# A change to a kernel

A Trainium2 kernel in raw Bass. Each change is traced through the code before it is run; then its result is given, and at the end why.

## The inputs

From the reference program:

~~~python
D_MODEL = 1024
BATCH = 1
SEQ = 512
DEPTH = 2
MLA_HEADS = 8
MLA_NOPE = 64
MLA_ROPE = 32
MLA_V = 64
Q_LORA = 256
KV_LORA = 256
DIFF_HEADS = 4
DIFF_D = 64
D_FF = 4 * D_MODEL
MLA_WIDTH = MLA_HEADS * MLA_V
DIFF_WIDTH = DIFF_HEADS * 2 * DIFF_D
D_MIX = MLA_WIDTH + DIFF_WIDTH
OFF_CQ = 0
OFF_CKV = OFF_CQ + Q_LORA
OFF_KR = OFF_CKV + KV_LORA
OFF_DQ = OFF_KR + MLA_ROPE
OFF_DK = OFF_DQ + DIFF_HEADS * 2 * DIFF_D
OFF_DV = OFF_DK + DIFF_HEADS * 2 * DIFF_D
P_IN = OFF_DV + DIFF_HEADS * 2 * DIFF_D
Q_BLOCK = 128
ROPE_THETA = 10000.0
EPS = 1e-6
SUBLN_EPS = 1e-5
kernel_name = "hybrid_mla_diffattn_alibi_encoder"
_drawn_inputs = setup_inputs
def setup_inputs(seed: int = 0) -> dict:
    key = jax.random.key(seed)
    ks = jax.random.split(key, 18)
    f32 = jnp.float32
    L = DEPTH
    def w(k, shape, fan_in):
        return jax.random.normal(k, shape, f32) * (fan_in ** -0.5)
    def gain(k, shape):
        return 1.0 + 0.01 * jax.random.normal(k, shape, f32)
    return {
        "x": jax.random.normal(ks[0], (BATCH, SEQ, D_MODEL), f32),
        "w_in": w(ks[1], (L, D_MODEL, P_IN), D_MODEL),
        "g_mix": gain(ks[2], (L, D_MODEL)),
        "g_q": gain(ks[3], (L, Q_LORA)),
        "g_kv": gain(ks[4], (L, KV_LORA)),
        "w_uq": w(ks[5], (L, Q_LORA, MLA_HEADS * (MLA_NOPE + MLA_ROPE)), Q_LORA),
        "w_ukv": w(ks[6], (L, KV_LORA, MLA_HEADS * (MLA_NOPE + MLA_V)), KV_LORA),
        "lam_q1": 0.1 * jax.random.normal(ks[7], (L, DIFF_D), f32),
        "lam_k1": 0.1 * jax.random.normal(ks[8], (L, DIFF_D), f32),
        "lam_q2": 0.1 * jax.random.normal(ks[9], (L, DIFF_D), f32),
        "lam_k2": 0.1 * jax.random.normal(ks[10], (L, DIFF_D), f32),
        "g_sub": gain(ks[11], (L, 2 * DIFF_D)),
        "w_out": w(ks[12], (L, D_MIX, D_MODEL), D_MIX),
        "g_mlp": gain(ks[13], (L, D_MODEL)),
        "w_up": w(ks[14], (L, D_MODEL, D_FF), D_MODEL),
        "w_down": w(ks[15], (L, D_FF, D_MODEL), D_FF),
        "g_final": gain(ks[16], (D_MODEL,)),
    }
def setup_inputs(seed=0):
    import zlib
    import numpy as np
    out = dict(_drawn_inputs(seed))
    spreads = {}
    factors = {'g_mix': 5.301,
     'g_q': 8.0,
     'g_kv': 8.0,
     'lam_q2': 4.606,
     'g_sub': 26.975,
     'g_mlp': 5.051,
     'g_final': 32.244}
    for name, (base, spread) in spreads.items():
        noise = np.random.default_rng([zlib.crc32(name.encode()), seed]).standard_normal(out[name].shape)
        drawn = base * np.exp(spread * noise) if base else spread * noise
        out[name] = __import__('jax').numpy.asarray(drawn.astype(out[name].dtype))
    for name, factor in factors.items():
        out[name] = (out[name] * factor).astype(out[name].dtype)
    return out
~~~

## The kernel

This version passes the check below. Parts that the changes do not touch are left out, as marked.

~~~python
import math
from contextlib import ExitStack
import concourse.bass as bass
from concourse import mybir
F32 = mybir.dt.float32
F32R = mybir.dt.float32r
ALU = mybir.AluOpType
ACT = mybir.ActivationFunctionType
AX_X = mybir.AxisListType.X
P = 128
SEQ, D_MODEL, DEPTH = 512, 1024, 2
KD = D_MODEL // P
TT = SEQ // P
MLA_HEADS, NOPE, ROPE, MLA_V = 8, 64, 32, 64
LORA = 256
KC = LORA // P
DIFF_HEADS, DIFF_D = 4, 64
D_FF = 4 * D_MODEL
QK = NOPE + ROPE
DIFF_W = DIFF_HEADS * 2 * DIFF_D
OFF_CQ, OFF_CKV, OFF_KR = 0, LORA, 2 * LORA
OFF_DQ = OFF_KR + ROPE
OFF_DK = OFF_DQ + DIFF_W
OFF_DV = OFF_DK + DIFF_W
P_IN = OFF_DV + DIFF_W
EPS, SUBLN_EPS = 1e-6, 1e-5
ROPE_THETA = 10000.0
FC = 4
CHUNKS = D_FF // (FC * P)
BLK = 1024
# ... lines 31 to 36 left out
G_MIX, G_MLP = 0, DEPTH * KD
# ... lines 38 to 40 left out
G_SUB = G_KV + DEPTH * KC
G_ROWS = G_SUB + DEPTH
# ... lines 43 to 46 left out
LATENT_USES = ["cq0", "cq1", "ckv0", "ckv1", "kr"]
HEAD_USES = [f"{d}{g}" for g in range(DIFF_HEADS) for d in ("dk", "dq")]
# ... lines 49 to 54 left out
        for use in (f"dk{g}", f"dq{g}"):
# ... lines 56 to 58 left out
    for use, n in (("q0", 9), ("kp0", 11), ("v0", 12), ("v1", 13), ("q1", 15), ("v2", 16), ("v3", 18)):
# ... lines 60 to 79 left out
HALVES = list(range(KD // 2, KD)) + list(range(KD // 2))
# ... lines 81 to 90 left out
USES = EARLY_USES + OUTM_USES + MLP_USES
USE = {u: k for k, u in enumerate(USES)}
BANK = {}
# ... lines 94 to 96 left out
        BANK[u] = banks[k % len(banks)]
NTH = {}
BANK_USES = [0] * 4
# ... lines 100 to 102 left out
MISC = ["mix_c", "mix_b", "q_c", "q_b", "kv_c", "kv_b"]
# ... lines 104 to 106 left out
MISC_AT = {m: k for k, m in enumerate(MISC)}
BLOCKS = [(u, 0) for u in LATENT_USES] + [("dv", b) for b in range(TT)] + [(u, 0) for u in HEAD_USES]
# ... lines 109 to 112 left out
BLOCK_AT = {b: k for k, b in enumerate(BLOCKS)}
NBLK = len(BLOCKS)
STAGES = 2
RING = 4
SLOTS = RING + 1
OUTD_AT, OUTM_AT = BLOCK_AT[("outd", 0)], BLOCK_AT[("outm", 2)]
SLOT = [b % RING if b < OUTD_AT else
# ... lines 120 to 122 left out
STAGE = [b % STAGES for b in range(NBLK)]
assert (NBLK - OUTM_AT) % RING == 0
assert SLOT[BLOCK_AT[("ukv", 0)]] == RING - 1
def previous(b, slots=SLOT):
    before = [a for a in range(b) if slots[a] == slots[b]]
    if before:
        return before[-1]
    return max(a for a in range(NBLK) if slots[a] == slots[b]) - NBLK
CHAIN = 3
def trunk(nc, x, w_in, g_mix, g_q, g_kv, w_uq, w_ukv, lam_q1, lam_k1, lam_q2, lam_k2,
# ... lines 133 to 141 left out
    u_hi = place("u_hi", [P, KD, SEQ], F32R)
# ... lines 143 to 157 left out
    xin = place("xin", [P, TT, D_MODEL], F32, region)
# ... lines 159 to 162 left out
    stage = place("stage", [P, STAGES, BLK], F32)
    w_at = at_byte[0]
    w_hi = place("w_hi", [P, SLOTS, BLK], F32R)
# ... lines 166 to 179 left out
    ident = place("ident", [P, P], F32)
# ... lines 181 to 185 left out
    g_rows = place("g_rows", [P, P], F32, region + 16 * kb)
    g_cols = place("g_cols", [P, G_ROWS], F32)
    gsl = place("gsl", [P, DEPTH], F32)
    lam_r = place("lam_r", [4, 2, DIFF_D], F32, region + 17 * kb)
    lam_s = place("lam_s", [4, 4], F32)
    lam_b = place("lam_b", [P, DEPTH], F32)
    nmx = place("nmx", [P, 6], F32)
    rsum = place("rsum", [P, 6], F32)
    coefs = place("coefs", [P, 6], F32)
    tabq = consts[:, C_TABQ:C_TABQ + SEQ]
    tabk = consts[:, C_TABK:C_TABK + SEQ]
    sign = consts[0:4, C_SIGN:C_SIGN + DEPTH]
# ... lines 198 to 203 stand in the diff
            sem = ctx.enter_context(nc.semaphore(name))
            per_layer[id(sem)] = per
            counters.append(sem)
            return sem
        def once(name):
            return ctx.enter_context(nc.semaphore(name))
        stage_full = [once(f"stage_full{s}") for s in range(STAGES)]
        w_hi_made, w_lo_made = counter("w_hi_made", NBLK), counter("w_lo_made", NBLK)
        proj_done = counter("proj_done", len(USES))
        bank_free = [counter(f"bank{b}_free", BANK_USES[b]) for b in range(4)]
        misc_done, misc_free = counter("misc_done", len(MISC)), counter("misc_free", len(MISC))
        u_hi_made, u_lo_made = counter("u_hi_made", 2 * KD), counter("u_lo_made", 2 * KD)
        sq_ready, ss_acc = counter("sq_ready", 2 * KD + 2 * KC), counter("ss_acc", 2 * KD + 2 * KC)
# ... lines 217 to 222 left out
        v_hi_made, k_hi_made = counter("v_hi_made", TT), counter("k_hi_made", MLA_HEADS)
        q_hi_made, q_lo_made = (counter(n, MLA_HEADS) for n in ("q_hi_made", "q_lo_made"))
        sc_done, sc_free = (counter(n, 2 * DSTEPS + MSTEPS) for n in ("sc_done", "sc_free"))
        mx_ready, e_ready = counter("mx_ready", MSTEPS), counter("e_ready", 2 * DSTEPS)
        coef_ready, t1_ready, w_ready = counter("coef_ready", STEPS), counter("t1_ready", DSTEPS), counter("w_ready", DSTEPS)
        p_ready = counter("p_ready", MSTEPS)
        tr_done, pt_hi_made, pt_lo_made = (counter(n, STEPS) for n in ("tr_done", "pt_hi_made", "pt_lo_made"))
        o_half = counter("o_half", MLA_HEADS)
        o_hi_made, o_lo_made = counter("o_hi_made", KD), counter("o_lo_made", KD)
        hid_f, hid_hi_made, hid_lo_made = (counter(n, CHUNKS * FC) for n in ("hid_f", "hid_hi_made", "hid_lo_made"))
        chain_done = counter("chain_done", CHAIN)
# ... lines 234 to 239 stand in the diff
            return (l + 1) * per_layer[id(sem)] + k
        def freed(use):
            return bank_free[BANK[use]]
        def read_out(l, use):
            return freed(use), val(freed(use), l, NTH[use] + 1)
        def taken(l, use):
            return freed(use), val(freed(use), l, NTH[use])
        def stream_ready(l, j):
            return read_out(l - 1, f"down{CHUNKS - 1}_{j}")
        def block_used(l, b):
            if b < 0:
                l, b = l - 1, b + NBLK
            name, i = BLOCKS[b]
            if name == "dv":
                return dv_done, val(dv_done, l, i + 1)
            use = name
            if name in ("uq", "ukv"):
                use = LAST_Q
            elif name in ("outd", "outm"):
                use = f"{name}{2 * i + 1}"
            elif name.startswith("up"):
                use = f"{name}_{i}"
            elif name.startswith("down"):
                use = f"{name}_{2 * i + 1}"
            return proj_done, val(proj_done, l, USE[use] + 1)
        def staged(l, b):
            s = STAGE[b]
            return stage_full[s], (l * STAGE.count(s) + STAGE[:b].count(s) + 1) * 16
# ... lines 268 to 281 left out
        def u_low(k):
            return u_lo[:, (k + KD // 2) % KD, :]
        def layers(eng):
            return range(DEPTH)
        def cols(tile, base, l, per=1):
            return tile[:, bass.ds(l * per + base, 1)]
        def block_parts(b):
# ... lines 289 to 294 left out
            if name == "uq":
                hi = lambda t, s: t[:, s, :].rearrange("p (h c) -> p h c", h=MLA_HEADS)
                st = lambda s: stage[:, s, 0:MLA_HEADS * QK].rearrange("p (h c) -> p h c", h=MLA_HEADS)
                half = ROPE // 2
                return hi, st, [(0, 0, QK), (QK, NOPE + half, half), (QK + half, NOPE, half)]
            if name == "ukv":
                hi = lambda t, s: t[:, s, :].rearrange("p (a h c) -> p h a c", a=2, h=MLA_HEADS)
                st = lambda s: stage[:, s, :].rearrange("p (h a c) -> p h a c", a=2, h=MLA_HEADS)
                return hi, st, [(0, 0, 2)]
            hi = lambda t, s: t[:, s:s + 1, :]
            st = lambda s: stage[:, s:s + 1, :]
            return hi, st, [(0, 0, BLK)]
# ... lines 307 to 353 stand in the diff
                sp.dma_start(out[0, tt * P:(tt + 1) * P, :], yout[:, tt, :]).then_inc(y_out, 16)
            sp.wait_ge(y_out, 16 * TT)
        @block.gpsimd
        def _(pool):
            nc.gpsimd.memset(ident[:, :], 0.0).then_inc(consts_made, 1)
            nc.gpsimd.memset(ones[:, :], 1.0).then_inc(consts_made, 1)
            nc.gpsimd.memset(mhalf[:, :], -0.5).then_inc(consts_made, 1)
            pool.wait_ge(consts_made, 3)
            nc.gpsimd.affine_select(out=ident[:, :], in_=ident[:, :], compare_op=ALU.not_equal, fill=1.0,
                                    base=0, pattern=[[-1, P]], channel_multiplier=1).then_inc(consts_made, 1)
# ... lines 364 to 369 stand in the diff
            def t1(l, i):
                pool.wait_ge(coef_ready, val(coef_ready, l, i + 1))
                t = 2 * (i % 3) + 1
                nc.gpsimd.tensor_scalar(e_slot(t), e_slot(t), coefs[:, t:t + 1], cols(lam_b, 0, l), ALU.mult, ALU.mult
                                        ).then_inc(t1_ready, 1)
            def normalise(l, i):
                pool.wait_ge(coef_ready, val(coef_ready, l, DSTEPS + i + 1))
                t = p_slot(i)
                nc.gpsimd.tensor_scalar(e_t[:, t, :], e_t[:, t, :], coefs[:, t:t + 1], 1.0, ALU.mult, ALU.mult
# ... lines 379 to 395 left out
        def _(act):
            for w, r0, n in ((g_mix, G_MIX, DEPTH * KD), (g_mlp, G_MLP, DEPTH * KD), (g_q, G_Q, DEPTH * KC),
                             (g_kv, G_KV, DEPTH * KC), (g_sub, G_SUB, DEPTH)):
                act.dma_start(g_rows[r0:r0 + n, :], w.rearrange("l (t p) -> (l t) p", p=P)).then_inc(g_in, 16)
            act.dma_start(g_rows[G_FINAL:G_FINAL + KD, :], g_final.rearrange("(t p) -> t p", p=P)).then_inc(g_in, 16)
            def split(l, b):
                s, r = SLOT[b], STAGE[b]
                act.wait_ge(*staged(l, b))
                act.wait_ge(*block_used(l, previous(b)))
                hi, st, parts = block_parts(b)
                for d, f, n in parts:
                    last = nc.scalar.activation(hi(w_hi, s)[:, :, d:d + n], st(r)[:, :, f:f + n], ACT.Copy)
                last.then_inc(w_hi_made, 1)
            def square(l, n, src):
                act.wait_ge(ss_acc, val(ss_acc, l, n - 1))
                nc.scalar.activation(tmp_s[:, n % 2, :], src, ACT.Square).then_inc(sq_ready, 1)
# ... lines 412 to 425 left out
            def hi_pt(l, n):
                act.wait_ge(tr_done, val(tr_done, l, n + 1))
                if n % TT == 0:
                    g = n // TT
                    act.wait_ge(misc_done, val(misc_done, l, MISC_AT[f"pv{g - 1}"] + 1 if g else 0))
                q = n % TT
                nc.scalar.activation(pt_hi[:, :, q * P:(q + 1) * P], TR_BANKS[n % 2].rearrange("p (k c) -> p k c", k=TT),
                                     ACT.Copy).then_inc(pt_hi_made, 1)
            def gen(l, use):
# ... lines 435 to 440 left out
                elif use[0] == "v":
                    tt = int(use[1:])
                    act.wait_ge(proj_done, val(proj_done, l, USE[use] + 1))
                    nc.scalar.activation(v_pack[:, tt, :, 0, :], bank[BANK[use]].rearrange("p (h c) -> p h c", h=MLA_HEADS),
                                         ACT.Copy).then_inc(v_hi_made, 1)
                elif use[0] == "k":
                    j = int(use[2:])
                    act.wait_ge(proj_done, val(proj_done, l, USE[use] + 1))
                    act.wait_ge(sc_done, val(sc_done, l, 2 * DSTEPS + TT * (2 * j - 2) if j else 2 * (DSTEPS - TT)))
                    if j == 1:
                        act.wait_ge(misc_done, val(misc_done, l, MISC_AT[f"pv{DIFF_HEADS - 1}"] + 1))
# ... lines 452 to 455 left out
                elif use[0] == "q":
# ... lines 457 to 459 left out
                    nc.scalar.activation(q_tile(hd)[0], tmp_y[:, 0, :], ACT.Copy).then_inc(q_hi_made, 1)
            def pv_out(l, g):
                act.wait_ge(misc_done, val(misc_done, l, MISC_AT[f"pv{g}"] + 1))
                if g < DIFF_HEADS:
                    act.wait_ge(o_lo_made, val(o_lo_made, l, g))
                    nc.scalar.activation(tmp_s[:, 0, :], MISC_BANK[:, :], ACT.Copy)
                    nc.scalar.activation(tmp_s[:, 1, :], MISC_BANK[:, :], ACT.Square).then_inc(misc_free, 1)
                else:
                    act.wait_ge(misc_free, val(misc_free, l, MISC_AT[f"pv{g}"]))
                    nc.scalar.activation(tmp_s[0:MLA_V, 1, :], MISC_BANK[MLA_V:P, :], ACT.Copy).then_inc(o_half, 1)
            def o_split(l, n, t):
                if n < DIFF_HEADS:
                    act.wait_ge(misc_free, val(misc_free, l, MISC_AT[f"sub{n}_b"] + 1))
# ... lines 473 to 484 stand in the diff
                    square(l, j, h[:, j, :])
                    nc.scalar.activation(gh[:, j, :], h[:, j, :], ACT.Copy, scale=g_cols[:, G_FINAL + j:G_FINAL + j + 1]
                                         ).then_inc(gh_made, 1)
                    return
                if j == 0:
                    act.wait_ge(proj_done, val(proj_done, l - 1, USE[f"up{CHUNKS - 1}_{FC - 1}"] + 1))
# ... lines 491 to 506 stand in the diff
                                             ).then_inc(kr_half, 1)
                    elif use != "ckv1":
                        act.wait_ge(*read_out(l, use))
                        square(l, KD + k, e_t[:, k, :])
                for b in range(TT):
                    split(l, BLOCK_AT[("dv", b)] + RING)
                    if b == 0:
                        act.wait_ge(*read_out(l, "ckv1"))
                        square(l, KD + 3, e_t[:, 3, :])
                    if b in (2, 3):
                        for i in (0, 1) if b == 2 else (2, 3):
                            act.wait_ge(c_ready, val(c_ready, l, i + 1))
                            nc.scalar.activation(c_hi[:, i, :], e_t[:, i, :], ACT.Copy).then_inc(c_hi_made, 1)
# ... lines 520 to 525 left out
                for n in range(STEPS + 5):
# ... lines 527 to 539 left out
                    if n in (DSTEPS - 4, DSTEPS + 3):
                        for p in (0, 1) if n == DSTEPS - 4 else (2, 3):
                            act.wait_ge(kr_ready, val(kr_ready, l, 2))
                            act.wait_ge(sc_done, val(sc_done, l, 2 * (DSTEPS - TT)))
                            if p >= 2:
                                act.wait_ge(misc_done, val(misc_done, l, MISC_AT[f"pv{DIFF_HEADS - 1}"] + 1))
# ... lines 546 to 602 left out
        def _(dve):
# ... lines 604 to 608 left out
            def split(l, b):
                s, r = SLOT[b], STAGE[b]
                dve.wait_ge(w_hi_made, val(w_hi_made, l, b + 1))
                if BLOCKS[b][0] == "kr":
                    dve.wait_ge(*block_used(l, previous(b)))
                hi, st, parts = block_parts(b)
                for d, f, n in parts:
                    dst = (hi(w_hi, s)[:, :, 2 * ROPE + d:2 * ROPE + d + n] if BLOCKS[b][0] == "kr"
                           else hi(w_lo, s)[:, :, d:d + n])
                    last = nc.vector.tensor_tensor(dst, st(r)[:, :, f:f + n],
                                                   hi(w_hi, s)[:, :, d:d + n].bitcast(F32), ALU.subtract)
                last.then_inc(w_lo_made, 1)
            def add_square(l, n, first):
                dve.wait_ge(sq_ready, val(sq_ready, l, n + 1))
                if first:
                    nc.vector.tensor_copy(ss[:, :], tmp_s[:, n % 2, :]).then_inc(ss_acc, 1)
                else:
                    dve.wait_ge(ss_acc, val(ss_acc, l, n))
                    nc.vector.tensor_tensor(ss[:, :], ss[:, :], tmp_s[:, n % 2, :], ALU.add).then_inc(ss_acc, 1)
# ... lines 628 to 669 left out
            def gen(l, use):
# ... lines 671 to 681 left out
                elif use[0] == "o":
                    j = int(use[4:])
                    dve.wait_ge(sq_ready, val(sq_ready, l, j + 1))
                    nc.vector.tensor_tensor(h[:, j, :], h[:, j, :], b[:, :], ALU.add).then_inc(freed(use), 1)
                elif use[0] == "q":
                    dve.wait_ge(d_lo_made, val(d_lo_made, l, 2 * DIFF_HEADS))
                    dve.wait_ge(q_lo_made, val(q_lo_made, l, int(use[1:])))
                    nc.vector.tensor_tensor(tmp_y[:, 0, :], b[:, :], tabq, ALU.mult).then_inc(freed(use), 1)
            def gen_low(l, use):
                b = bank[BANK[use]]
                if use[0] == "d":
# ... lines 693 to 695 left out
                    nc.vector.tensor_tensor(lo, tmp_y[:, i % 2, :], hi.bitcast(F32), ALU.subtract).then_inc(d_lo_made, 1)
                    split(l, BLOCK_AT[(use, 0)] + RING)
                elif use[0] == "v":
                    tt = int(use[1:])
                    dve.wait_ge(v_hi_made, val(v_hi_made, l, tt + 1))
                    nc.vector.tensor_tensor(v_pack[:, tt, :, 1, :], b.rearrange("p (h c) -> p h c", h=MLA_HEADS),
                                            v_pack[:, tt, :, 0, :].bitcast(F32), ALU.subtract).then_inc(freed(use), 1)
                elif use[0] == "k":
                    j = int(use[2:])
                    for p in range(2):
                        dve.wait_ge(k_hi_made, val(k_hi_made, l, 2 * j + p + 1))
                        s = 2 * (j % 2) + p
                        last = nc.vector.tensor_tensor(k_pack[0:NOPE, s, 1, :], b[p * NOPE:(p + 1) * NOPE, :],
                                                       k_pack[0:NOPE, s, 0, :].bitcast(F32), ALU.subtract)
                    last.then_inc(freed(use), 1)
# ... lines 711 to 719 left out
            def pv_out(l, g):
                hd = g - DIFF_HEADS
                p = (hd % 2) * MLA_V
                dve.wait_ge(o_half, val(o_half, l, hd + 1))
                dve.wait_ge(o_lo_made, val(o_lo_made, l, DIFF_HEADS + hd // 2))
                nc.vector.tensor_tensor(tmp_s[p:p + MLA_V, 0, :], MISC_BANK[0:MLA_V, :], tmp_s[0:MLA_V, 1, :], ALU.add
                                        ).then_inc(misc_free, 1)
            def stream_low(l, k, j):
                dve.wait_ge(u_hi_made, val(u_hi_made, l, KD + k + 1))
# ... lines 729 to 745 stand in the diff
                    nc.vector.scalar_tensor_tensor(out=u_low(j), in0=h[:, j, :], scalar=cols(g_cols, G_MIX + j, l, KD),
# ... lines 747 to 759 stand in the diff
                    b = bank[BANK[use]]
                    dve.wait_ge(proj_done, val(proj_done, l, USE[use] + 1))
                    if use != "kr":
                        nc.vector.tensor_tensor(e_t[:, k, :], b[:, :], rb[:, :], ALU.mult).then_inc(freed(use), 1)
                        if use == "cq1":
                            add_square(l, KD, True)
                            add_square(l, KD + 1, False)
                    else:
                        if l == 0:
                            dve.wait_ge(c_in, 16)
                            dve.wait_ge(lam_e, 2)
                            nc.vector.tensor_scalar(lam_s[:, 2:2 + DEPTH], sign, lam_s[:, 1:2], None, ALU.mult
                                                    ).then_inc(lam_m, 1)
                        link(l, nc.vector.tensor_tensor(ck[0:2 * ROPE, :], tabk[0:2 * ROPE, :], rb[0:2 * ROPE, :], ALU.mult))
                        dve.wait_ge(kr_half, val(kr_half, l, 1))
                        nc.vector.tensor_tensor(krf[0:2 * ROPE, :], b[0:2 * ROPE, :], krf[0:2 * ROPE, :], ALU.add
                                                ).then_inc(freed(use), 1)
                        dve.wait_ge(*read_out(l, use))
                        link(l, nc.vector.tensor_tensor(krf[0:2 * ROPE, :], krf[0:2 * ROPE, :], ck[0:2 * ROPE, :], ALU.mult))
                        link(l, nc.vector.tensor_copy(ck[0:ROPE, :], krf[ROPE:2 * ROPE, :]))
                        nc.vector.tensor_tensor(krf[NOPE:QK, :], krf[0:ROPE, :], ck[0:ROPE, :], ALU.add
# ... lines 781 to 787 stand in the diff
                        stat_col(l, MISC_AT["q_c"], LORA, EPS)
                        add_square(l, KD + 2, True)
                        add_square(l, KD + 3, False)
                    if b == 1:
                        stat_row(l, MISC_AT["q_b"], rb_c[:, :])
                        for t in range(KC):
                            nc.vector.scalar_tensor_tensor(out=e_t[:, t, :], in0=e_t[:, t, :],
                                                           scalar=cols(g_cols, G_Q + t, l, KC), in1=rb_c[:, :],
                                                           op0=ALU.mult, op1=ALU.mult).then_inc(c_ready, 1)
# ... lines 797 to 803 left out
                for t in range(KC, 2 * KC):
                    nc.vector.scalar_tensor_tensor(out=e_t[:, t, :], in0=e_t[:, t, :],
                                                   scalar=cols(g_cols, G_KV + t - KC, l, KC), in1=rb_c[:, :],
                                                   op0=ALU.mult, op1=ALU.mult).then_inc(c_ready, 1)
# ... lines 808 to 811 left out
                for tt in range(TT):
                    dve.wait_ge(dv_hi_made, val(dv_hi_made, l, tt + 1))
# ... lines 814 to 933 left out
        def _(pe):
            def three(acc, terms, first, last):
                for t, ((a_hi, a_lo), (b_hi, b_lo)) in enumerate(terms):
                    for m, (a, b) in enumerate(((a_hi, b_hi), (a_hi, b_lo), (a_lo, b_hi))):
                        mm = nc.tensor.matmul(acc, a, b, start=first and t == 0 and m == 0,
                                              stop=last and t == len(terms) - 1 and m == 2)
                return mm
            def wtile(s, k, w=P):
                return w_hi[:, s, k * w:(k + 1) * w], w_lo[:, s, k * w:(k + 1) * w]
            def u(k):
                return u_hi[:, k, :], u_low(k)
            def stat_c(l, m, src=None):
                pe.wait_ge(misc_free, val(misc_free, l, m))
                for tt in range(TT):
                    mm = nc.tensor.matmul(MISC_BANK[:, tt:tt + 1], (ss[:, tt * P:(tt + 1) * P] if src is None
                                                                   else src[:, tt * P:(tt + 1) * P]),
                                          ones[:, 0:1], start=True, stop=True)
                mm.then_inc(misc_done, 1)
            def stat_b(l, m, k):
                pe.wait_ge(pow_done, val(pow_done, l, k + 1))
                pe.wait_ge(misc_free, val(misc_free, l, m))
                src = rs if k else rs_mix
                for tt in range(TT):
                    mm = nc.tensor.matmul(MISC_BANK[:, tt * P:(tt + 1) * P], src[:, tt:tt + 1].to_broadcast([P, P]), ident[:, :],
                                          start=True, stop=True)
                mm.then_inc(misc_done, 1)
            def score_pair(l, n):
# ... lines 961 to 966 left out
                for p, (a, b) in enumerate(((dq_hi, k_hi), (dq_hi, k_lo), (dq_lo, k_hi))):
                    for m in range(2):
                        rows = slice(m * DIFF_D, (m + 1) * DIFF_D)
                        mm = nc.tensor.matmul(SC_BANKS[(2 * n + m) % 3][:, :], a[rows, hd, q], b[rows, :],
# ... lines 971 to 985 left out
            def turn(l, n):
# ... lines 987 to 992 left out
                for kt in range(TT):
                    mm = nc.tensor.transpose(TR_BANKS[n % 2][:, kt * P:(kt + 1) * P], e_slot(t)[:, kt * P:(kt + 1) * P],
                                             ident[:, :])
                mm.then_inc(tr_done, 1)
            def values(l, g):
# ... lines 998 to 1009 left out
                for kt in range(TT):
                    for pt in (pt_hi, pt_lo):
                        mm = nc.tensor.matmul(MISC_BANK[:, :], v_pack[:, kt, hd, :, :].rearrange("p a c -> p (a c)"),
# ... lines 1013 to 1016 left out
            def head_sum(l, use, part):
                high, low = block_ready(l, BLOCK_AT[(use, 0)])
                pe.wait_ge(*high)
                pe.wait_ge(*low)
                pe.wait_ge(*taken(l, use))
                for t in part:
                    mm = three(bank[BANK[use]][:, :], [(wtile(SLOT[BLOCK_AT[(use, 0)]], t), u(t))], t == 0, t == KD - 1)
                if part[-1] == KD - 1:
                    mm.then_inc(proj_done, 1)
            def out_sum(l, use, part):
# ... lines 1027 to 1030 left out
                pe.wait_ge(*taken(l, use))
                s = SLOT[BLOCK_AT[(name, j // 2)]]
                for t in part:
# ... lines 1034 to 1036 left out
                    mm = three(bank[BANK[use]][:, :], [(w, o_tile(n))], t == 0, t == TT - 1)
                if part[-1] == TT - 1:
                    mm.then_inc(proj_done, 1)
            def latent_sum(l, use):
                pe.wait_ge(*taken(l, use))
# ... lines 1042 to 1044 left out
                for k in range(KC):
# ... lines 1046 to 1050 left out
                    if use[0] == "q":
                        terms.append((wtile(s, i), (c_hi[:, k, :], c_lo[:, k, :])))
                        continue
                    wv = [t[:, s, :] for t in (w_hi, w_lo)]
                    if use[0] == "k":
                        terms.append((tuple(w[:, i * P:(i + 1) * P] for w in wv), (c_hi[:, KC + k, :], c_lo[:, KC + k, :])))
                    else:
                        terms.append((tuple(c[:, KC + k, i * P:(i + 1) * P] for c in (c_hi, c_lo)),
# ... lines 1059 to 1089 stand in the diff
                for t in range(KD):
                    for m in range(2):
                        mm = nc.tensor.matmul(bank[BANK["kr"]][:, :], w_hi[:, SLOT[BLOCK_AT[("kr", 0)]], t * P:(t + 1) * P],
                                              u(t)[m], start=(t == 0 and m == 0), stop=(t == KD - 1 and m == 1))
                mm.then_inc(proj_done, 1)
                pe.wait_ge(pt_lo_made, val(pt_lo_made, l, 0))
                pe.wait_ge(*read_out(l, "ckv0"))
                pe.wait_ge(*read_out(l, "ckv1"))
                for b in range(TT):
                    pe.wait_ge(w_hi_made, val(w_hi_made, l, BLOCK_AT[("dv", b)] + 1))
                    pe.wait_ge(w_lo_made, val(w_lo_made, l, BLOCK_AT[("dv", b)] + 1))
                    s = SLOT[BLOCK_AT[("dv", b)]]
                    for tt in range(TT):
                        for k in range(2):
                            kk = 2 * b + k
                            mm = three(DV_BANKS[tt][:, :], [((u(kk)[0][:, tt * P:(tt + 1) * P],
                                                              u(kk)[1][:, tt * P:(tt + 1) * P]),
                                                             wtile(s, k, SEQ))], kk == 0, kk == KD - 1)
                    mm.then_inc(dv_done, 1)
                    if b == 0:
                        pe.wait_ge(ss_acc, val(ss_acc, l, KD + 2))
# ... lines 1111 to 1113 left out
                    if b == 2:
                        pe.wait_ge(ss_acc, val(ss_acc, l, KD + 4))
# ... lines 1116 to 1165 left out
                def up_sum(l, c, i, part):
# ... lines 1167 to 1171 left out
                    for k in part:
                        if c == 0:
                            pe.wait_ge(u_lo_made, val(u_lo_made, l, KD + k + 1))
                        mm = three(bank[BANK[use]][:, :], [(wtile(SLOT[BLOCK_AT[(f"up{c}", i)]], HALVES[k]), u(HALVES[k]))],
# ... lines 1176 to 1187 left out
                for kind, c in mlp_order()[1:]:
                    for i in range(FC):
# ... lines 1190 to 1196 left out
                        for j in range(2):
                            use = f"down{c}_{2 * i + j}"
                            pe.wait_ge(*taken(l, use))
                            for t in range(FC):
# ... lines 1201 to 1203 left out
                                mm = three(bank[BANK[use]][:, :], [(w, (hid_hi[:, c % 2, t, :], hid_lo[:, c % 2, t, :]))],
# ... lines 1205 to 1216 left out
            for tt in range(TT):
                for j in range(KD // 2):
                    mm = nc.tensor.transpose(Y_BANKS[1][tt][:, j * P:(j + 1) * P],
# ... lines 1220 to 1224 left out
def shape_constants(np):
# ... lines 1226 to 1231 left out
    scale = f(QK ** -0.5)
# ... lines 1233 to 1261 left out
~~~

## The check

Each version is built for the chip and then run in the instruction-level simulator with its race detector on. The run must end, and the outputs must be finite and agree with the reference within bounds. A version can fail by a data race, a semaphore race, a deadlock, NaN or inf, wrong values, a read of memory that it has not written, or a refusal by the build. The simulator fills memory that was never written with NaN and refuses most reads of bytes that still belong to an earlier tile.

## Change 1, to the kernel above

~~~diff
--- before.py
+++ after.py
@@ -198,6 +198,7 @@
     with ExitStack() as ctx:
         bank = [ctx.enter_context(nc.psum_tensor(f"bank{b}", [P, SEQ], F32)) for b in range(8)]
         MISC_BANK, SC_BANKS, TR_BANKS, DV_BANKS = bank[5], bank[2:5], bank[6:8], [bank[2], bank[3], bank[6], bank[7]]
+        X_BANKS = [bank[b] for b in (4, 5, 6, 7, 2, 3, 4, 5)]
         Y_BANKS = ([bank[b] for b in (4, 6, 7, 0)], [bank[b] for b in (1, 2, 3, 5)])
         per_layer, counters = {}, []
         def counter(name, per):
@@ -234,6 +235,7 @@
         x_in = [once(f"x_in{j}") for j in range(KD // 2)]
         c_in, g_in, lam_in, consts_made = once("c_in"), once("g_in"), once("lam_in"), once("consts_made")
         xt_done, gt_done, gt_copied = once("xt_done"), once("gt_done"), once("gt_copied")
+        h_left, h_right = once("h_left"), once("h_right")
         lam_e, lam_m, lam_done = once("lam_e"), once("lam_m"), once("lam_done")
         gh_made, yt_done, y_left, y_right, y_out = (once(n) for n in ("gh_made", "yt_done", "y_left", "y_right", "y_out"))
         def val(sem, l, k):
@@ -307,47 +309,51 @@
         block = ctx.enter_context(nc.Block())
         @block.sync
         def _(sp):
-            for sem in counters:
-                sp.sem_inc(sem, per_layer[id(sem)] - (2 if any(sem is f for f in bank_free[0:4]) else 0))
+            def load(l, b):
+                name, i = BLOCKS[b]
+                s = STAGE[b]
+                dst = stage[:, s, :]
+                if name == "dv":
+                    src = w_in[l].rearrange("(k p) m -> p k m", p=P)[:, 2 * i:2 * i + 2, OFF_DV:P_IN]
+                    dst = dst.rearrange("p (k m) -> p k m", k=2)
+                elif name == "uq":
+                    src = w_uq[l][i * P:(i + 1) * P, :]
+                    dst = stage[:, s, 0:MLA_HEADS * QK]
+                elif name == "ukv":
+                    src = w_ukv[l][i * P:(i + 1) * P, :]
+                elif name == "kr":
+                    src = w_in[l].rearrange("(k p) m -> p k m", p=P)[:, :, OFF_KR:OFF_DQ]
+                    dst = stage[:, s, 0:KD * ROPE].rearrange("p (k m) -> p k m", k=KD)
+                elif name in ("outd", "outm"):
+                    k0 = KD // 2 if name == "outd" else 0
+                    src = w_out[l].rearrange("(k p) m -> p k m", p=P)[:, k0:k0 + TT, i * 256:(i + 1) * 256]
+                    dst = dst.rearrange("p (k m) -> p k m", k=TT)
+                elif name.startswith("down"):
+                    c = int(name[4:])
+                    src = w_down[l].rearrange("(k p) m -> p k m", p=P)[:, c * FC:(c + 1) * FC, i * 256:(i + 1) * 256]
+                    dst = dst.rearrange("p (k m) -> p k m", k=FC)
+                else:
+                    if name.startswith("up"):
+                        w, c0 = w_up, (int(name[2:]) * FC + i) * P
+                    else:
+                        base = {"cq": OFF_CQ, "ckv": OFF_CKV, "dk": OFF_DK, "dq": OFF_DQ}[name[:-1]]
+                        w, c0 = w_in, base + int(name[-1]) * P
+                    src = w[l].rearrange("(k p) m -> p k m", p=P)[:, :, c0:c0 + P]
+                    dst = dst.rearrange("p (k m) -> p k m", k=KD)
+                sp.dma_start(dst, src).then_inc(stage_full[s], 16)
+            load(0, 0)
             for j in range(KD // 2):
                 sp.dma_start(xin[:, :, j * 2 * P:(j + 1) * 2 * P],
                              x[0].rearrange("(t p) d -> p t d", p=P)[:, :, j * 2 * P:(j + 1) * 2 * P]).then_inc(x_in[j], 16)
+            load(0, 1)
             for l in layers(sp):
-                for b, (name, i) in enumerate(BLOCKS):
-                    if l == 0 and b == 2:
+                for b in range(STAGES if l == 0 else 0, NBLK):
+                    if l == 0 and b == RING:
                         sp.dma_start(consts[:, :], cst).then_inc(c_in, 16)
-                    s, last = STAGE[b], previous(b, STAGE)
+                    last = previous(b, STAGE)
                     sp.wait_ge(w_hi_made, val(w_hi_made, l, last + 1))
                     sp.wait_ge(w_lo_made, val(w_lo_made, l, last + 1))
-                    dst = stage[:, s, :]
-                    if name == "dv":
-                        src = w_in[l].rearrange("(k p) m -> p k m", p=P)[:, 2 * i:2 * i + 2, OFF_DV:P_IN]
-                        dst = dst.rearrange("p (k m) -> p k m", k=2)
-                    elif name == "uq":
-                        src = w_uq[l][i * P:(i + 1) * P, :]
-                        dst = stage[:, s, 0:MLA_HEADS * QK]
-                    elif name == "ukv":
-                        src = w_ukv[l][i * P:(i + 1) * P, :]
-                    elif name == "kr":
-                        src = w_in[l].rearrange("(k p) m -> p k m", p=P)[:, :, OFF_KR:OFF_DQ]
-                        dst = stage[:, s, 0:KD * ROPE].rearrange("p (k m) -> p k m", k=KD)
-                    elif name in ("outd", "outm"):
-                        k0 = KD // 2 if name == "outd" else 0
-                        src = w_out[l].rearrange("(k p) m -> p k m", p=P)[:, k0:k0 + TT, i * 256:(i + 1) * 256]
-                        dst = dst.rearrange("p (k m) -> p k m", k=TT)
-                    elif name.startswith("down"):
-                        c = int(name[4:])
-                        src = w_down[l].rearrange("(k p) m -> p k m", p=P)[:, c * FC:(c + 1) * FC, i * 256:(i + 1) * 256]
-                        dst = dst.rearrange("p (k m) -> p k m", k=FC)
-                    else:
-                        if name.startswith("up"):
-                            w, c0 = w_up, (int(name[2:]) * FC + i) * P
-                        else:
-                            base = {"cq": OFF_CQ, "ckv": OFF_CKV, "dk": OFF_DK, "dq": OFF_DQ}[name[:-1]]
-                            w, c0 = w_in, base + int(name[-1]) * P
-                        src = w[l].rearrange("(k p) m -> p k m", p=P)[:, :, c0:c0 + P]
-                        dst = dst.rearrange("p (k m) -> p k m", k=KD)
-                    sp.dma_start(dst, src).then_inc(stage_full[s], 16)
+                    load(l, b)
             for tt in range(TT):
                 sp.wait_ge(y_left, tt + 1)
                 sp.wait_ge(y_right, tt + 1)
@@ -364,6 +370,10 @@
             for side, (a, b) in enumerate(((lam_q1, lam_q2), (lam_k1, lam_k2))):
                 pool.dma_start(lam_r[0:2, side, :], a).then_inc(lam_in, 16)
                 pool.dma_start(lam_r[2:4, side, :], b).then_inc(lam_in, 16)
+            pool.wait_ge(*staged(0, 1))
+            pool.wait_ge(*block_used(0, previous(1)))
+            pool.wait_ge(w_hi_made, val(w_hi_made, 0, 1))
+            nc.gpsimd.tensor_copy(w_hi[:, SLOT[1], :], stage[:, STAGE[1], :]).then_inc(w_hi_made, 1)
             def power(l, m, k, dst):
                 pool.wait_ge(misc_free, val(misc_free, l, m + 1))
                 nc.gpsimd.tensor_tensor(dst[:, :], rc[:, :], mhalf[:, :], ALU.pow).then_inc(pow_done, 1)
@@ -473,12 +483,6 @@
                 else:
                     act.wait_ge(misc_free, val(misc_free, l, MISC_AT[f"pv{2 * n - DIFF_HEADS + 1}"] + 1))
                 nc.scalar.activation(t[0], tmp_s[:, 0, :], ACT.Copy).then_inc(o_hi_made, 1)
-            for j in range(1, KD, 2):
-                act.wait_ge(xt_done, j + 1)
-                nc.scalar.activation(h[:, j, :], bank[j % 4][:, :], ACT.Copy).then_inc(bank_free[j % 4], 1)
-            for b in range(2):
-                split(0, b)
-            act.wait_ge(gt_copied, 1)
             def stream(l, j):
                 act.wait_ge(*stream_ready(l, j))
                 if l == DEPTH:
@@ -491,16 +495,45 @@
                 nc.scalar.activation(u_hi[:, j, :], h[:, j, :], ACT.Copy, scale=cols(g_cols, G_MIX + j, l, KD)
                                      ).then_inc(u_hi_made, 1)
                 square(l, j, h[:, j, :])
-            for j in range(KD):
-                stream(0, j)
+            def first_high(j):
+                act.wait_ge(xt_done, j + 1)
+                nc.scalar.activation(u_hi[:, j, :], X_BANKS[j][:, :], ACT.Copy, scale=cols(g_cols, G_MIX + j, 0, KD)
+                                     ).then_inc(u_hi_made, 1)
+            def first_copy(j):
+                act.wait_ge(u_lo_made, val(u_lo_made, 0, j + 1))
+                nc.scalar.activation(h[:, j, :], X_BANKS[j][:, :], ACT.Copy).then_inc(h_left, 1)
+            split(0, 0)
+            act.wait_ge(gt_copied, 1)
+            for j in range(4):
+                first_high(j)
+            first_copy(0)
+            first_copy(1)
+            for j in range(4, KD):
+                first_high(j)
+            act.wait_ge(h_left, 2)
+            square(0, 0, h[:, 0, :])
+            square(0, 1, h[:, 1, :])
+            first_copy(4)
+            act.wait_ge(w_hi_made, val(w_hi_made, 0, 2))
+            split(0, 2)
+            first_copy(2)
+            first_copy(3)
+            act.wait_ge(h_left, 5)
+            for n, j in enumerate((4, 2, 3)):
+                square(0, n + 2, h[:, j, :])
+            split(0, 3)
+            for j in range(5, KD):
+                act.wait_ge(h_right, j - 4)
+                square(0, j, h[:, j, :])
+            split(0, RING)
+            split(0, RING + 1)
             for l in layers(act):
                 if l == 0:
-                    for b in range(2, RING):
-                        split(0, b)
                     act.wait_ge(lam_e, 1)
                     nc.scalar.activation(lam_s[:, 1:2], lam_s[:, 0:1], ACT.Exp).then_inc(lam_e, 1)
                 for k, use in enumerate(LATENT_USES):
-                    split(l, k + RING)
+                    if l or k >= 2:
+                        split(l, k + RING)
                     if use == "kr":
                         act.wait_ge(proj_done, val(proj_done, l, USE[use] + 1))
                         nc.scalar.activation(krf[0:2 * ROPE, :], bank[BANK[use]][2 * ROPE:4 * ROPE, :], ACT.Copy
@@ -729,17 +762,6 @@
                 nc.vector.scalar_tensor_tensor(out=u_low(j), in0=h[:, j, :], scalar=cols(g_cols, G_MLP + j, l, KD),
                                                in1=u_hi[:, j, :].bitcast(F32), op0=ALU.mult, op1=ALU.subtract
                                                ).then_inc(u_lo_made, 1)
-            for j in range(0, KD, 2):
-                dve.wait_ge(xt_done, j + 1)
-                nc.vector.tensor_copy(h[:, j, :], bank[j % 4][:, :]).then_inc(bank_free[j % 4], 1)
-                if j == 0:
-                    dve.wait_ge(gt_done, 1)
-                    nc.vector.tensor_copy(g_cols[:, :], bank[6][:, 0:G_ROWS]).then_inc(gt_copied, 1)
-            dve.wait_ge(lam_in, 64)
-            nc.vector.tensor_tensor_reduce(lam_r[:, 0, :], lam_r[:, 0, :], lam_r[:, 1, :], 1.0, 0.0, ALU.mult, ALU.add,
-                                           lam_s[:, 0:1]).then_inc(lam_e, 1)
-            for b in range(2):
-                split(0, b)
             def stream(l, j):
                 if l < DEPTH:
                     dve.wait_ge(u_hi_made, val(u_hi_made, l, j + 1))
@@ -747,13 +769,38 @@
                                                    in1=u_hi[:, j, :].bitcast(F32), op0=ALU.mult, op1=ALU.subtract
                                                    ).then_inc(u_lo_made, 1)
                 add_square(l, j, j == 0)
+            def first_low(j):
+                dve.wait_ge(u_hi_made, val(u_hi_made, 0, j + 1))
+                nc.vector.scalar_tensor_tensor(out=u_low(j), in0=X_BANKS[j][:, :], scalar=cols(g_cols, G_MIX + j, 0, KD),
+                                               in1=u_hi[:, j, :].bitcast(F32), op0=ALU.mult, op1=ALU.subtract
+                                               ).then_inc(u_lo_made, 1)
+            def first_copy(j):
+                nc.vector.tensor_copy(h[:, j, :], X_BANKS[j][:, :]).then_inc(h_right, 1)
+            for sem in counters:
+                dve.sem_inc(sem, per_layer[id(sem)])
+            dve.wait_ge(gt_done, 1)
+            nc.vector.tensor_copy(g_cols[:, :], bank[1][:, 0:G_ROWS]).then_inc(gt_copied, 1)
+            split(0, 0)
+            dve.wait_ge(gt_copied, 1)
             for j in range(KD):
-                stream(0, j)
+                first_low(j)
+            split(0, 1)
+            first_copy(5)
+            add_square(0, 0, True)
+            add_square(0, 1, False)
+            split(0, 2)
+            first_copy(6)
+            first_copy(7)
+            for n in range(2, KD):
+                add_square(0, n, False)
+            split(0, 3)
+            dve.wait_ge(lam_in, 64)
+            nc.vector.tensor_tensor_reduce(lam_r[:, 0, :], lam_r[:, 0, :], lam_r[:, 1, :], 1.0, 0.0, ALU.mult, ALU.add,
+                                           lam_s[:, 0:1]).then_inc(lam_e, 1)
+            split(0, RING)
+            split(0, RING + 1)
             for l in layers(dve):
                 chain[0] = 0
-                if l == 0:
-                    for b in range(2, RING):
-                        split(0, b)
                 stat_col(l, MISC_AT["mix_c"], D_MODEL, EPS)
                 stat_row(l, MISC_AT["mix_b"], rb[:, :])
                 for k, use in enumerate(LATENT_USES):
@@ -781,7 +828,8 @@
                                                 ).then_inc(kr_ready, 1)
                         nc.vector.tensor_tensor(krf[QK:P, :], krf[0:ROPE, :], ck[0:ROPE, :], ALU.add
                                                 ).then_inc(kr_ready, 1)
-                    split(l, k + RING)
+                    if l or k >= 2:
+                        split(l, k + RING)
                 for b in range(TT):
                     split(l, BLOCK_AT[("dv", b)] + RING)
                     if b == 0:
@@ -1059,31 +1107,66 @@
                                       tuple(w[:, MLA_HEADS * NOPE:] for w in wv)))
                 three(acc, terms, True, True).then_inc(proj_done, 1)
             pe.wait_ge(consts_made, 4)
+            for i in range(16):
+                nc.tensor.transpose(bank[7][:, 0:P], ident[:, :], ident[:, :])
             pe.wait_ge(g_in, 96)
-            nc.tensor.transpose(bank[6][:, 0:G_ROWS], g_rows[0:G_ROWS, :], ident[0:G_ROWS, 0:G_ROWS]).then_inc(gt_done, 1)
-            for j in range(KD):
+            nc.tensor.transpose(bank[1][:, 0:G_ROWS], g_rows[0:G_ROWS, :], ident[0:G_ROWS, 0:G_ROWS]).then_inc(gt_done, 1)
+            def first_turn(j):
                 pe.wait_ge(x_in[j // 2], 16)
-                if j >= 4:
-                    pe.wait_ge(bank_free[j % 4], val(bank_free[j % 4], -1, -1 + BANK_USES[j % 4]))
+                if j >= 6:
+                    pe.wait_ge(u_lo_made, val(u_lo_made, 0, j - 5))
+                    pe.wait_ge(h_left, j - 5)
                 for tt in range(TT):
-                    mm = nc.tensor.transpose(bank[j % 4][:, tt * P:(tt + 1) * P], xin[:, tt, j * P:(j + 1) * P], ident[:, :])
+                    mm = nc.tensor.transpose(X_BANKS[j][:, tt * P:(tt + 1) * P], xin[:, tt, j * P:(j + 1) * P], ident[:, :])
                 mm.then_inc(xt_done, 1)
+            def first_sum(part):
+                for k in part:
+                    pe.wait_ge(u_hi_made, val(u_hi_made, 0, k + 1))
+                    for m, w in enumerate(wtile(SLOT[0], k)):
+                        nc.tensor.matmul(bank[BANK["cq0"]][:, :], w, u_hi[:, k, :], start=(k == 0 and m == 0), stop=False)
+            for j in range(4):
+                first_turn(j)
+            pe.wait_ge(w_hi_made, val(w_hi_made, 0, 1))
+            pe.wait_ge(w_lo_made, val(w_lo_made, 0, 1))
+            pe.wait_ge(*taken(0, "cq0"))
+            first_sum(range(0, 2))
+            first_turn(4)
+            first_turn(5)
+            first_sum(range(2, 4))
+            first_turn(6)
+            first_turn(7)
+            first_sum(range(4, KD))
+            for k in range(KD):
+                pe.wait_ge(u_lo_made, val(u_lo_made, 0, k + 1))
+                mm = nc.tensor.matmul(bank[BANK["cq0"]][:, :], wtile(SLOT[0], k)[0], u_low(k), start=False, stop=k == KD - 1)
+            mm.then_inc(proj_done, 1)
+            pe.wait_ge(gt_copied, 1)
+            head_sum(0, "cq1", range(KD))
+            pe.wait_ge(h_left, 5)
+            head_sum(0, "ckv0", range(KD))
+            pe.wait_ge(h_right, 3)
+            pe.wait_ge(ss_acc, val(ss_acc, 0, KD))
+            stat_c(0, MISC_AT["mix_c"])
+            head_sum(0, "ckv1", range(0, KD // 2))
+            stat_b(0, MISC_AT["mix_b"], 0)
+            head_sum(0, "ckv1", range(KD // 2, KD))
             for l in layers(pe):
-                for use in ("cq0", "cq1"):
-                    pe.wait_ge(w_hi_made, val(w_hi_made, l, BLOCK_AT[(use, 0)] + 1))
-                    pe.wait_ge(w_lo_made, val(w_lo_made, l, BLOCK_AT[(use, 0)] + 1))
-                    pe.wait_ge(*taken(l, use))
-                for t in range(KD):
-                    pe.wait_ge(u_lo_made, val(u_lo_made, l, t + 1))
+                if l:
                     for use in ("cq0", "cq1"):
-                        mm = three(bank[BANK[use]][:, :], [(wtile(SLOT[BLOCK_AT[(use, 0)]], t), u(t))], t == 0, t == KD - 1)
-                        if t == KD - 1:
-                            mm.then_inc(proj_done, 1)
-                pe.wait_ge(ss_acc, val(ss_acc, l, KD))
-                stat_c(l, MISC_AT["mix_c"])
-                head_sum(l, "ckv0", range(KD))
-                stat_b(l, MISC_AT["mix_b"], 0)
-                head_sum(l, "ckv1", range(KD))
+                        pe.wait_ge(w_hi_made, val(w_hi_made, l, BLOCK_AT[(use, 0)] + 1))
+                        pe.wait_ge(w_lo_made, val(w_lo_made, l, BLOCK_AT[(use, 0)] + 1))
+                        pe.wait_ge(*taken(l, use))
+                    for t in range(KD):
+                        pe.wait_ge(u_lo_made, val(u_lo_made, l, t + 1))
+                        for use in ("cq0", "cq1"):
+                            mm = three(bank[BANK[use]][:, :], [(wtile(SLOT[BLOCK_AT[(use, 0)]], t), u(t))], t == 0, t == KD - 1)
+                            if t == KD - 1:
+                                mm.then_inc(proj_done, 1)
+                    pe.wait_ge(ss_acc, val(ss_acc, l, KD))
+                    stat_c(l, MISC_AT["mix_c"])
+                    head_sum(l, "ckv0", range(KD))
+                    stat_b(l, MISC_AT["mix_b"], 0)
+                    head_sum(l, "ckv1", range(KD))
                 pe.wait_ge(w_hi_made, val(w_hi_made, l, BLOCK_AT[("kr", 0)] + 1))
                 pe.wait_ge(w_lo_made, val(w_lo_made, l, BLOCK_AT[("kr", 0)] + 1))
                 pe.wait_ge(*taken(l, "kr"))
~~~

### Trace

1. Hunks in order.
- `X_BANKS` = banks 4,5,6,7,2,3,4,5. New once-semaphores `h_left`, `h_right`.
- SP: the initial counter increments go. `load` is factored out; blocks 0 and 1 load without a wait, the loop begins at b=2, and `consts` moves to b=4.
- Pool: copies `stage[:, 1]` into `w_hi[:, SLOT[1]]` and increments `w_hi_made`.
- ACT: the start-up copies and streams become `first_high`, `first_copy`, reordered squares, and splits 0, 2, 3, 4, 5.
- DVE: the counter increments arrive, with the full `per_layer` for the bank counters too; then `first_low`, `first_copy`, and splits 0 to 5. The lambda reduction moves later.
- PE: 16 warm-up transposes into bank 7, gains into bank 1, and a special layer-0 opening.

2. Counter offsets. Do the bank counters still add up? The removed copies incremented `bank_free[j % 4]` twice per bank, which the old `- 2` offset. Both are gone, so `taken(0, "cq0")` wants `per_layer` plus its ordinal and gets it.

3. Can anyone increment a counter before DVE adds the base? ACT's `split(0, 0)` waits `block_used(0, previous(0))`; `previous(0)` is negative, so the threshold on `proj_done` is a positive count within the base. DVE adds `w_hi_made` and `w_lo_made` before `proj_done`, by creation order. `first_high` sits behind `gt_copied`, which DVE increments after the whole loop. PE's `first_turn(6)` wait on `u_lo_made` wants base+1, which the base cannot meet. Ordered.

4. Block 1 by Pool. Values with the base removed: ACT's split of block 0 makes `w_hi_made` 1; Pool waits for 1 and for `stage_full[1]` at 16, and makes 2; ACT waits for 2 before `split(0, 2)`. So 1, 2, 3 have one possible author each. DVE's `split(0, 1)` waits for 2. SP's reload of stage 1 (b=3) has `last` = 1, hence `w_hi_made` 2 and `w_lo_made` 2, so Pool and DVE have both finished reading. The operands are SBUF, [128, 1024] each; Pool touches no PSUM.

5. Stage and slot reuse. b=2: `last` = 0, waits 1 and 1. b=4 (kr): `last` = 2, waits 3 and 3. b=5 (dv0): waits 4 and 4. ACT's split of b=4 rewrites slot 0 after the proj_done of `cq0`; b=5 rewrites slot 1 after `cq1`. Inside the latent loop, `if l or k >= 2` skips exactly b=4 and 5 on both engines. No block is split twice or missed. A middle layer-1 trip starts at b=0 as before.

6. PSUM at the start. Warm-up writes bank 7 and `first_turn(3)` writes it again; PE matmuls complete in program order according to the Trainium skill's TensorE page. Bank 1 gets the gains, DVE copies them, and PE waits `gt_copied` before `cq1`. `first_turn(6)` reuses bank 4 after `u_lo_made` 1 and `h_left` 1; `first_turn(7)` reuses bank 5 after 2 and 2. These cover `first_high`, `first_low` and `first_copy` for j=0 and 1.

7. Can ACT and DVE read one bank together? The Trainium skill's PSUM page counts even read against read as a collision. `first_low(j)` waits `u_hi_made` j+1, so ACT's first read is over. ACT's `first_copy(j)` waits `u_lo_made` j+1, so DVE's read is over. DVE's own `first_copy(5)`, (6), (7) follow its eight `first_low` calls, and ACT never copies those three. The pairs alternate.

8. Later owners of the banks. `BANK` is filled in unseen lines; the uses lie in banks 0 to 3. The `cq0` sum starts while j=4, 5 (banks 2, 3) are yet to be turned and bank 1 may still hold gains, so it needs bank 0. The assignment `banks[k % len(banks)]` and the waits (`gt_copied` before `cq1`) suit 0,1,2,3, but the list itself is unprinted. Before `ckv0`, `h_left` 5 covers the copies of 0,1,4,2,3, including bank 2; before `ckv1` and the MISC bank 5, `h_right` 3 covers banks 3, 4 and 5. All `u_lo_made` up to 8 were waited for in `cq0`. Banks 6 and 7 are thereby free for the dv sums.

9. `cq0` arithmetic. `first_sum` adds w_hi·u_hi and w_lo·u_hi with `start` only at k=0, m=0; the last loop adds w_hi·u_lo, with `stop` at k=7. These are the same three terms as `three`; interleaved transposes start groups only in other banks. `u_low(k)` is used by both writer and reader.

10. Squares. Order n=0..7 uses h 0,1,4,2,3,5,6,7: each once. `square` n=2 needs ss_acc 1, n=4 needs 3. h reads wait `h_left` 2, then 5, then `h_right` 1,2,3. DVE reads `tmp_s` by n, not by j. The later update `h[:, j, :]` waits `sq_ready` j+1, which under the permuted order no longer names h j; but DVE has already waited for `sq_ready` 8 in `add_square`, after every square and copy.

11. Cycle search. ACT: after `first_high(7)` come squares 0 and 1, copy 4, split 2, copies 2 and 3, squares 2–4, split 3, squares 5–7. DVE: split 1, copy 5, adds 0 and 1, split 2, copies 6 and 7, adds 2–7, split 3. Split 1 needs Pool only; split 2 needs ACT's split 2, which needs only SP's b=2. ACT's split 3 needs SP's b=3, released by DVE's split 1. Square 4 needs add 2, fed by square 2. Squares 5–7 need copies 5–7, earlier on DVE. PE's turn 6 needs `u_lo_made` 1 and copy 0, which ACT issues before `first_high(4)`. `cq0` needs block 0's splits, both issued before ACT and DVE use gains. ACT's `lam_e` 1 comes from DVE after its split 3. ACT's split 5 needs `cq1`, which needs block 1 and `gt_copied`. PE's `stat_b` needs Pool's power after DVE's `stat_col`, which follows split 5; none needs the second half of `ckv1`. No cycle.

12. Overlays. `xin` lies at `region`, `g_rows` and `lam_r` behind it; what shares those bytes is unprinted. Now `u_hi` and `u_lo` are written while `xin` is still read, and `lam_r` is read after `u_lo` and `ss`. `u_hi` is placed without an explicit address, before xin. ACT's old `u_hi`, `tmp_s` and `w_hi` writes were not ordered against the `lam_r` reduction, while DVE's old `u_lo` writes from j=2 on and its `w_lo` writes of blocks 2 and 3 came behind an `ss_acc` wait that covers it, so for those nothing printed settles this.

13. Remaining operands. `first_low` has one PSUM input, one SBUF tensor and an SBUF scalar, and DVE waits `gt_copied` itself. `consts` is issued before b=4, and its reader waits `c_in`.

14. Weighing: no printed line yields a fault. The riskiest new access is PE's reuse of banks 4 and 5 for j=6, 7, closed by `pe.wait_ge(h_left, j - 5)` beside the `u_lo_made` wait. The residual doubt is the unprinted overlay and `BANK` map. The forecast is that the version will pass.

Verdict before the run: it passes the check (chance of passing: 82 in 100).

### Result

The version passed the check. It also gave the right result on a Trainium2 chip.

## Why change 1 passed

A near version failed with a data race:

~~~text
PsumBankConflict: PSUM bank conflict (core 0): Activation READ(bank4) and the earlier DVE READ(bank4) both use PSUM bank 4, partitions 0-31, and nothing orders them: the earlier instruction is DVE instruction #3 and engine Activation is only synchronized with DVE instructions through #1.
[cut]
~~~

From that version to this one:

~~~diff
--- before.py
+++ after.py
@@ -501,4 +501,5 @@
                                      ).then_inc(u_hi_made, 1)
             def first_copy(j):
+                act.wait_ge(u_lo_made, val(u_lo_made, 0, j + 1))
                 nc.scalar.activation(h[:, j, :], X_BANKS[j][:, :], ACT.Copy).then_inc(h_left, 1)
             split(0, 0)
@@ -525,4 +526,6 @@
                 act.wait_ge(h_right, j - 4)
                 square(0, j, h[:, j, :])
+            split(0, RING)
+            split(0, RING + 1)
             for l in layers(act):
                 if l == 0:
@@ -530,5 +533,6 @@
                     nc.scalar.activation(lam_s[:, 1:2], lam_s[:, 0:1], ACT.Exp).then_inc(lam_e, 1)
                 for k, use in enumerate(LATENT_USES):
-                    split(l, k + RING)
+                    if l or k >= 2:
+                        split(l, k + RING)
                     if use == "kr":
                         act.wait_ge(proj_done, val(proj_done, l, USE[use] + 1))
~~~

The easiest place to break is the shared reading of the start-up PSUM banks. DVE's `first_low(j)` and ACT's `first_copy(j)` both read `X_BANKS[j]`. The Trainium skill's PSUM page counts two engines on one bank and quadrant as a collision even when both only read; the message applies the same rule.

DVE's read follows ACT's first one through `dve.wait_ge(u_hi_made, val(u_hi_made, 0, j + 1))`. ACT's second read follows DVE's through `act.wait_ge(u_lo_made, val(u_lo_made, 0, j + 1))`. The near version lacked that second line.

Its message shows a DVE read and an ACT read of bank 4. These are likely `first_low(0)` and `first_copy(0)`, since `X_BANKS[0]` is bank 4 and no DVE wait stood between `gt_copied` and that copy. ACT was synchronized only through DVE #1, which fits the copy that increments `gt_copied`, while the conflicting read is #3, after block 0's split.

Banks 3, 4 and 5 for j=5 to 7 need no such line, because DVE copies those itself after its `first_low` calls. PE's overwrite of banks 4 and 5 waits for both `u_lo_made` and `h_left`. The check passed, and the version also gave the right result on a chip.

The trace in hindsight. Step 7 decided it: it names the read-read rule and the wait whose absence failed the near version. Step 14 ranked PE's reuse of banks 4 and 5 as riskiest instead.

Step 11 is false in "which needs only SP's b=2": ACT also waits `val(w_hi_made, 0, 2)`, so Pool's copy of block 1 is needed too; no cycle follows.

Step 12 is false in "were not ordered against the `lam_r` reduction": old squares from n=2 waited for `ss_acc`, which DVE raised after the reduction. Only squares 0 and 1, `u_hi` up to j=2 and the splits of blocks 0 and 1 were free of it.

Step 8 is false in "bank 1 may still hold gains, so it needs bank 0": `first_sum` waits for `u_hi_made` 1, which ACT raises only after `gt_copied`, so the gains have been copied out by then and bank 1 was not ruled out.

Steps 8 and 12 rested on left-out lines, the `BANK` map and the `region` overlays; the passing run settles both for this version.

To carry over. To carry over: when a change lets ACT and DVE both read the same quadrant of a PSUM bank directly, check that each pair of reads, whichever engine reads first, is ordered, here by a semaphore wait, because reads against reads also collide.
